# A change to a kernel

A Trainium2 kernel in Tile for eight cores. Each change is traced through the code before it is run; then its result is given, and at the end why.

## The inputs

From the reference program:

~~~python
D_MODEL = 1024
BATCH = 1
SEQ = 1024
DEPTH = 1
N_META = 16
BLOCK_Q = 128
META_PAD = BLOCK_Q - N_META
ATTN_HEADS = 8
HEAD_DIM = 64
ATTN_WIDTH = ATTN_HEADS * HEAD_DIM
CONV_GROUPS = 8
CONV_WIDTH = 512
CONV_K = 3
D_FF = 2816
NORM_EPS = 1e-6
IN_SPLITS = (ATTN_WIDTH, ATTN_WIDTH, ATTN_WIDTH, ATTN_HEADS,
             CONV_WIDTH, CONV_WIDTH, CONV_WIDTH, D_MODEL, D_MODEL)
IN_COLS = ATTN_WIDTH * 3 + ATTN_HEADS + CONV_WIDTH * 3 + D_MODEL * 2
kernel_name = "hybrid_fox_shortconv_macaron_layer"
_drawn_inputs = setup_float32
def setup_float32(seed: int = 0) -> dict:
    key = jax.random.key(0)
    ks = jax.random.split(key, 24)
    nrm = lambda k, shape, scale: jax.random.normal(k, shape, jnp.float32) * scale
    gain = lambda k: 1.0 + 0.05 * jax.random.normal(k, (DEPTH, D_MODEL), jnp.float32)
    return {
        "x": nrm(ks[0], (BATCH, SEQ, D_MODEL), 1.0),
        "meta_tokens": nrm(ks[1], (N_META, D_MODEL), 1.0),
        "w_in": nrm(ks[2], (DEPTH, D_MODEL, IN_COLS), D_MODEL ** -0.5),
        "b_forget": nrm(ks[3], (DEPTH, ATTN_HEADS), 0.1),
        "conv_w": nrm(ks[4], (DEPTH, CONV_K, CONV_WIDTH), CONV_K ** -0.5),
        "w_attn_branch": nrm(ks[5], (DEPTH, ATTN_WIDTH, D_MODEL), ATTN_WIDTH ** -0.5),
        "w_conv_branch": nrm(ks[6], (DEPTH, CONV_WIDTH, D_MODEL), CONV_WIDTH ** -0.5),
        "w_out": nrm(ks[7], (DEPTH, D_MODEL, D_MODEL), D_MODEL ** -0.5),
        "g_ffn1_pre": gain(ks[8]),
        "g_ffn1_post": gain(ks[9]),
        "w_ffn1_in": nrm(ks[10], (DEPTH, D_MODEL, 2 * D_FF), D_MODEL ** -0.5),
        "w_ffn1_out": nrm(ks[11], (DEPTH, D_FF, D_MODEL), D_FF ** -0.5),
        "g_mix_pre": gain(ks[12]),
        "g_mix_post": gain(ks[13]),
        "g_ffn2_pre": gain(ks[14]),
        "g_ffn2_post": gain(ks[15]),
        "w_ffn2_in": nrm(ks[16], (DEPTH, D_MODEL, 2 * D_FF), D_MODEL ** -0.5),
        "w_ffn2_out": nrm(ks[17], (DEPTH, D_FF, D_MODEL), D_FF ** -0.5),
    }
def setup_float32(seed=0):
    import zlib
    import numpy as np
    out = dict(_drawn_inputs(seed))
    spreads = {}
    factors = {'b_forget': 2.966, 'g_ffn2_post': 3.631}
    for name, (base, spread) in spreads.items():
        noise = np.random.default_rng([zlib.crc32(name.encode()), seed]).standard_normal(out[name].shape)
        drawn = base * np.exp(spread * noise) if base else spread * noise
        out[name] = __import__('jax').numpy.asarray(drawn.astype(out[name].dtype))
    for name, factor in factors.items():
        out[name] = (out[name] * factor).astype(out[name].dtype)
    return out
def setup_inputs():
    return {k: jnp.asarray(v).astype(jnp.bfloat16) for k, v in setup_float32(0).items()}
~~~

## The kernel

This version passes the check below. Parts that the changes do not touch are left out, as marked.

~~~python
import numpy as np
import ml_dtypes
import concourse.bass as bass
from concourse import mybir
from concourse.libnrt import PhysicalAddress, get_dma_mask_from_physical, logical_to_physical_core_id
FP = mybir.dt.float32
BF = mybir.dt.bfloat16
I32 = mybir.dt.int32
ACT = mybir.ActivationFunctionType
OP = mybir.AluOpType
AX = mybir.AxisListType
ET = mybir.EngineType
EPS = 1e-6
D = 1024
FH = 1408
NF = 11
T = 272
CHUNKS = ((0, 2), (2, 5), (5, 8), (8, 11))
# ... lines 19 to 45 left out
def kernel(tc, ins, outs):
    nc = tc.nc
    out_d = outs[0]
    pe, act, dve, pool, sp = nc.tensor, nc.scalar, nc.vector, nc.gpsimd, nc.sync
# ... lines 50 to 52 left out
    ):
        def st(shape, dt, name, tag=None, bufs=1):
            return sb.tile(shape, dt, name=name, tag=tag or name, bufs=bufs)
        def pmm(name, shape=(128, 512), dt=FP):
            return ps.tile(list(shape), dt, name=name, tag="mm", bufs=3)
        def pS(name):
            return ps.tile([128, 1024], FP, name=name, tag="S", bufs=2)
        def pT(name, shape=(128, 512), dt=FP):
            return ps.tile(list(shape), dt, name=name, tag="t", bufs=1)
# ... lines 62 to 67 left out
        mask_d = nc.inline_tensor(_masks(), name="c_mask")
        x_d = ins["x"][0]
        xt = [st([128, D], BF, "xa"), st([128, D], BF, "xb"), st([16, D], BF, "xm", "mx2")]
        sp.dma_start(out=xt[0][:], in_=x_d[bass.ds(g * 128, 128), :])
        sp.dma_start(out=xt[2][:], in_=ins["meta_tokens"][:, :])
        ident = st([128, 128], BF, "ident")
        act.dma_start(out=ident[:], in_=ident_d[:, :])
        vecs1 = st([8, 128], BF, "vecs1")
# ... lines 76 to 162 stand in the diff
        dve.memset(warm[:], 0.0)
        h = [st([128, D], FP, "h0"), st([128, D], FP, "h1")]
        OFF, NT = (0, 144, 128), (128, 128, 16)
        CS = (slice(0, 144), slice(144, 272))
        xn = st([128, 8, T], BF, "xn")
        KT = st([67, 8, 4, 128], BF, "KT")
        KM = st([67, 4, 16], BF, "KM")
        VT = st([128, 8, 256], BF, "VT")
        VM = st([16, 256], BF, "VM")
# ... lines 172 to 175 left out
        rv = {(ph, s, c): st([128, 512], BF, f"rv{ph}{s}{c}") for ph in ("f1", "mx") for s in range(2) for c in range(2)}
        shared = [KT, VT, *bsall, tlall, outbuf, rvm, *rv.values()]
        rv.update({("f2", s, c): rv["f1", s, c] for s in range(2) for c in range(2)})
        ozr = [st([128, 2, 128], BF, f"ozr{b}") for b in range(2)]
        zcr = st([128, 2, 2, 128], BF, "zcr")
# ... lines 181 to 187 stand in the diff
                sem = next(sems)
                for arm in tc.SwitchCoreId([ET.Pool], n=128):
                    ph = arm.pa.phys
                    to = PhysicalAddress.from_phys(ph ^ 1)
                    cc.remote_dma(dst, src, remote_sem=sem, pid=to.pnc, routing_id=to.rid,
                                  dma_engine_mask=get_dma_mask_from_physical(ph, ph ^ 1))
                cc.wait_inc(sem, 16, acquire=[dst])
            def bcast(dst, src):
                sem = next(sems)
                inc = cc.remote_dma_broadcast_einops(dst, src, remote_sem=sem, repeat="R p f -> S p R f")
                cc.wait_inc(sem, inc, acquire=[dst])
# ... lines 199 to 202 left out
            def quad_masks(ph, targets):
                taken, res = 0, [0] * len(targets)
# ... lines 205 to 211 left out
            def quad_send(parts, acquire):
                sem = next(sems)
                for arm in tc.SwitchCoreId([ET.Pool], n=512):
# ... lines 215 to 217 left out
                    for tp, mask in zip(targets, quad_masks(arm.pa.phys, targets)):
                        to = PhysicalAddress.from_phys(tp)
                        pcs = [([s], [bass.Dst(d, rid=to.rid, pnc=to.pnc, write_sem=sem.sem)]) for d, s in parts(r // 2)]
# ... lines 221 to 224 left out
            def spawn(delay, gen):
                item = [delay, gen]
                waiting.append(item)
                return item
            def tick():
                for item in list(waiting):
                    if item[0] > 0:
                        item[0] -= 1
                    elif next(item[1], "end") == "end":
                        waiting.remove(item)
            def finish(*items):
                for item in items:
                    if item in waiting:
                        waiting.remove(item)
                        for _ in item[1]:
# ... lines 240 to 292 stand in the diff
                n = cs.stop - cs.start
                if m == 0:
                    hid[s] = st([128, NF, n], BF, f"hid{ph}{s}", f"hid{s}")
# ... lines 296 to 302 stand in the diff
            own = {}
            pout = {}
            def proj_out(ph, s, c, nk, x, w, scale):
                if c == 0:
# ... lines 307 to 313 stand in the diff
                else:
# ... lines 315 to 382 stand in the diff
            for s in range(2):
                pool.memset(Qt[s][64:67, :, :], 1.0)
            msum = st([128, 4], FP, "msum")
            tg = [st([128, 2, 4, 128], BF, f"tg{i}") for i in range(2)]
# ... lines 387 to 390 left out
            def wsum(src, row, n, name):
                tmp = st([128, n, 8], FP, f"wt{name}", "wt", 2)
                dst = st([128, n], FP, f"ws{name}", "ws", 6)
                dve.tensor_tensor(tmp[:], src, tab[:, 8 * row:8 * row + 8].unsqueeze(1).to_broadcast([128, n, 8]), OP.mult)
                dve.tensor_reduce(dst[:], tmp[:], AX.X, OP.add)
                return dst
            def forget(s):
                parts = ((0, 128), (2, 16)) if s == 0 else ((1, 128),)
# ... lines 399 to 405 stand in the diff
                    dve.tensor_tensor(zs[0:n, 4 * i:4 * i + 4], zp[0:n, 4 * i:4 * i + 4], bfb[0:n, :], OP.add)
                for i, (t, n) in enumerate(parts):
                    act.activation(spl[0:n, 4 * i:4 * i + 4], zs[0:n, 4 * i:4 * i + 4], ACT.Softplus, scale=-1.0)
                yield
# ... lines 410 to 417 stand in the diff
                for i, (t, n) in enumerate(parts):
                    dve.tensor_copy(cum[0:n, 4 * i:4 * i + 4], cp[0:n, 8 * i + 4:8 * i + 8])
                if s == 0:
                    dve.tensor_copy(msum[:], cp[:, 8:12])
                bcast(bsall[s][:], bss[:])
                yield
# ... lines 424 to 433 left out
                aug = st([128, 8, 3], BF, f"aug{s}", "aug")
                g1 = st([128, 8], FP, f"g1{s}", "g1")
                for i, (t, n) in enumerate(parts):
                    q = slice(4 * i, 4 * i + 4)
                    dve.tensor_copy(aug[0:n, q, 0], G[0:n, q])
                    dve.tensor_tensor(g1[0:n, q], G[0:n, q], aug[0:n, q, 0], OP.subtract)
                    dve.tensor_copy(aug[0:n, q, 1], g1[0:n, q])
                    dve.tensor_tensor(aug[0:n, q, 2], g1[0:n, q], aug[0:n, q, 1], OP.subtract)
                yield
# ... lines 443 to 449 stand in the diff
                quad_send(lambda gg: [(KT[:, blk(gg)], Ks[s][:]), (VT[:, blk(gg), :], Vs[s][:])],
                          [KT[:, 0:4], VT[:, 0:4]] if s == 0 else [KT[:, 4:8], VT[:, 4:8]])
            def proj(name, w, m, cs):
# ... lines 453 to 462 stand in the diff
                    if s == 0:
                        eng(KM[0:64, 2 * m + hh, :], kp[64 * hh:64 * hh + 64, 128:144])
            def v_unit(t):
# ... lines 466 to 475 stand in the diff
                    else:
# ... lines 477 to 484 stand in the diff
                dve.tensor_tensor(ue[i][:, s, 2:130], ccs[:, 0:128], cip[:, 0:128], OP.mult)
                if s == 0:
# ... lines 487 to 496 stand in the diff
                tv = tlall[:].rearrange("p r (s x) -> p s x r", s=2)
                ha = wsum(tv[:, 0], 3, 4, "ta")
                wm_ = st([128, 4], FP, "wmt")
                dve.tensor_tensor(wm_[:], um[:], tab[:, 48:49].to_broadcast([128, 4]), OP.mult)
                dve.tensor_tensor(ha[:], ha[:], wm_[:], OP.add)
# ... lines 502 to 507 left out
                yield
                for i in range(2):
                    cy = st([128, 2, 128], BF, f"cy{i}", "cy", 2)
                    dve.tensor_scalar(cy[:], ue[i][:, :, 0:128], cw[:, i:i + 1], None, OP.mult)
                    dve.scalar_tensor_tensor(cy[:], ue[i][:, :, 1:129], cw[:, 2 + i:3 + i], cy[:], OP.mult, OP.add)
                    dve.scalar_tensor_tensor(cy[:], ue[i][:, :, 2:130], cw[:, 4 + i:5 + i], cy[:], OP.mult, OP.add)
# ... lines 514 to 551 stand in the diff
                dve.tensor_reduce(m0[b][:], ms[b][:], AX.X, OP.max)
                lsum[b] = st([128, 4, 2], FP, f"lsum{b}")
                oz[b] = st([128, 2, 128], BF, f"oz{b}")
            def att_s(b, hh):
                nb = 4 + 4 * b
                u = f"{b}{hh}"
# ... lines 558 to 566 stand in the diff
                p = st([128, 1040], BF, f"P{u}", "P", 2)
                act.activation(p[:, 0:128 * nb], S[:, 0:128 * nb], ACT.Exp, bias=nm[:], accum_out=lsum[b][:, hh, 1:2])
                act.activation(p[:, 1024:1040], ms[b][:, hh, :], ACT.Exp, bias=nm[:], accum_out=lsum[b][:, hh, 0:1])
                dve.tensor_tensor(ri[:], lsum[b][:, hh, 0:1], lsum[b][:, hh, 1:2], OP.add)
                dve.reciprocal(ri[:], ri[:])
                dve.tensor_scalar(p[:, 0:128 * nb], p[:, 0:128 * nb], ri[:], None, OP.mult)
                dve.tensor_scalar(p[:, 1024:1040], p[:, 1024:1040], ri[:], None, OP.mult)
                P[b, hh] = p
            def att_t(b, hh):
                nb = 4 + 4 * b
                u = f"{b}{hh}"
                p = P[b, hh]
                pt = st([128, 9, 128], BF, f"PT{u}", "PT", 2)
# ... lines 580 to 586 stand in the diff
                    eng(pt[:, 4 * q:4 * q + 4, :], tp[:, 0:4, :])
                    if q == 0:
                        dve.tensor_copy(pt[0:16, 8, :], tp[0:16, 4, :])
                if hh % 2 == 0:
# ... lines 591 to 611 stand in the diff
                    dve.scalar_tensor_tensor(mx[i][:], tg[i][:, b].rearrange("p m n -> p (m n)"), 1.0,
                                             br[:, 512 * i:512 * i + 512], OP.add, OP.mult)
                dve.tensor_tensor(mx[2][:], mx[0][:], mx[1][:], OP.add)
# ... lines 615 to 631 stand in the diff
            att_t(0, 2)
            att_s(1, 0)
# ... lines 634 to 650 stand in the diff
            tick()
            for i in range(2):
                for m in range(4):
# ... lines 654 to 674 stand in the diff
                    to = PhysicalAddress.from_phys(phys[0])
                    gg, half = r // 2, slice(64 * (r % 2), 64 * (r % 2) + 64)
                    blk = gg if b == 0 else 7 - gg
                    cc.remote_dma(outbuf[half, blk, :], o[half, :], remote_sem=sem, pid=to.pnc, routing_id=to.rid,
                                  dma_engine_mask=quad_masks(arm.pa.phys, [phys[0]])[0])
                    if r == 0:
                        cc.wait_inc(sem, 4 * 8, acquire=[outbuf[:, 4 * b:4 * b + 4, :]])
                        sp.dma_start(out=out_d[0][512 * b:512 * b + 512, :].rearrange("(b p) c -> p b c", p=128),
# ... lines 683 to 692 stand in the diff
~~~

## The check

Each version is built for the chip and then run in the instruction-level simulator with its race detector on. The run must end, and the outputs must be finite and agree with the reference within bounds. A version can fail by a data race, a semaphore race, a deadlock, NaN or inf, wrong values, a read of memory that it has not written, or a refusal by the build. The simulator fills memory that was never written with NaN and refuses most reads of bytes that still belong to an earlier tile. Tile gives a tile its slot at its first write; tiles of one tag take their slots in the order in which the code first writes them, while other ready work may be reordered; a deadlock over slots is found when the kernel is built.

## Change 1, to the kernel above

~~~diff
--- before.py
+++ after.py
@@ -76,87 +76,78 @@
         act.dma_start(out=vecs1[:], in_=ins["g_ffn1_pre"][0].rearrange("(k p) -> k p", p=128))
         act.preload_act_table(ACT.Silu)
         sp.dma_start(out=xt[1][:], in_=x_d[bass.ds(896 - g * 128, 128), :])
-        def load_ffn_in(name, n, chunks):
+        pend, W = {}, {}
+        last = [None]
+        def mm(*args, **kw):
+            last[0] = pe.matmul(*args, **kw)
+        def piece(key, shape, tag, src, part=None):
+            def go():
+                if key not in W:
+                    W[key] = st(shape, BF, "_".join(str(i) for i in key) if isinstance(key, tuple) else key, tag)
+                t = W[key][:] if part is None else W[key][:, part]
+                ins_ = sp.dma_start(out=t, in_=src)
+                if last[0] is not None:
+                    tc.add_manual_dep(ins_.ins, last[0].ins.name,
+                                      mybir.DependencyInfo(mybir.DependencyClass.Sync, mybir.DependencyReason.DATA))
+            pend.setdefault(key, []).append(go)
+        def load(*keys):
+            for k in keys:
+                for go in pend.pop(k):
+                    go()
+        for n, name in ((1, "w_ffn1_in"), (2, "w_ffn2_in")):
             w = ins[name][0].rearrange("(k p) c -> p k c", p=128)
-            res = []
-            for c in chunks:
-                lo, hi = CHUNKS[c]
-                pair = []
+            for c, (lo, hi) in enumerate(CHUNKS):
                 for ab in range(2):
-                    t = st([128, 8, 128 * (hi - lo)], BF, f"w{n}in{c}{ab}", f"win{c}{ab}")
-                    sp.dma_start(out=t[:], in_=w[:, :, bass.ds(f * FH + ab * 2816 + lo * 128, 128 * (hi - lo))])
-                    pair.append(t)
-                res.append(pair)
-            return res
-        def load_ffn_out(name, n, chunks, tags):
-            w = ins[name][0]
-            res = []
-            for c, (lo, hi) in enumerate(chunks):
-                t = st([128, hi - lo, D], BF, f"w{n}out{c}", tags[c])
-                sp.dma_start(out=t[:], in_=w[bass.ds(f * FH + lo * 128, 128 * (hi - lo)), :].rearrange("(k p) c -> p k c", p=128))
-                res += [t[:, k, :] for k in range(hi - lo)]
-            return res
-        def load_gain(name, tag):
-            t = st([128, D], BF, f"gb_{name}", tag)
-            sp.dma_start(out=t[:], in_=ins[name][0:1, :].to_broadcast([128, D]))
-            return t
-        w1in = load_ffn_in("w_ffn1_in", 1, range(4))
-        wm = []
-        for i, (lo, hi) in enumerate(((0, 4), (4, 8), (8, 11))):
-            t = st([128, hi - lo, 256], BF, f"wm{i}", ("tg0", "tg1", "mx0")[i])
-            sp.dma_start(out=t[:], in_=ins["w_ffn1_out"][0][bass.ds(f * FH + lo * 128, 128 * (hi - lo)), bass.ds(g * 256, 256)].rearrange("(k p) c -> p k c", p=128))
-            wm += [t[:, k, :] for k in range(hi - lo)]
-        w1out = load_ffn_out("w_ffn1_out", 1, CHUNKS, [f"wout{c}" for c in range(4)])
-        gpost = {"f1": load_gain("g_ffn1_post", "gb")}
+                    piece((f"w{n}in", c, ab), [128, 8, 128 * (hi - lo)], f"win{c}{ab}",
+                          w[:, :, bass.ds(f * FH + ab * 2816 + lo * 128, 128 * (hi - lo))])
+        KCH = {1: CHUNKS, 2: [(i, min(i + 2, NF)) for i in range(0, NF, 2)]}
+        KTAG = {1: [f"wout{c}" for c in range(4)], 2: ["wk", "wv", "wq", "wcc", "wci", "wcb"]}
+        for n, name in ((1, "w_ffn1_out"), (2, "w_ffn2_out")):
+            for c, (lo, hi) in enumerate(KCH[n]):
+                piece((f"w{n}out", c), [128, hi - lo, D], KTAG[n][c],
+                      ins[name][0][bass.ds(f * FH + lo * 128, 128 * (hi - lo)), :].rearrange("(k p) c -> p k c", p=128))
+        def wout(n, k):
+            c = [i for i, (lo, hi) in enumerate(KCH[n]) if lo <= k < hi][0]
+            return W[f"w{n}out", c][:, k - KCH[n][c][0], :]
+        WM = ((0, 4), (4, 8), (8, 11))
+        for i, (lo, hi) in enumerate(WM):
+            piece(("wm", i), [128, hi - lo, 256], ("tg0", "tg1", "mx0")[i],
+                  ins["w_ffn1_out"][0][bass.ds(f * FH + lo * 128, 128 * (hi - lo)), bass.ds(g * 256, 256)].rearrange("(k p) c -> p k c", p=128))
+        for ph, name, tag in (("f1", "g_ffn1_post", "gb"), ("mx", "g_mix_post", "xa"), ("f2", "g_ffn2_post", "xb")):
+            piece(("gpost", ph), [128, D], tag, ins[name][0:1, :].to_broadcast([128, D]))
+        wi = ins["w_in"][0].rearrange("(k p) c -> p k c", p=128)
+        for name, col, width, tag in (("wf", 1536, 4, "wf"), ("wk", 512, 256, "wk"), ("wv", 1024, 256, "wv"), ("wq", 0, 256, "wq"),
+                                      ("wcc", 2056, 256, "wcc"), ("wci", 2568, 256, "wci"), ("wcb", 1544, 256, "wcb"),
+                                      ("wga", 3080, 512, "win30"), ("wgc", 4104, 512, "win31")):
+            piece(name, [128, 8, width], tag, wi[:, :, bass.ds(f * width + col, width)])
+        mflat = mask_d[:, :, :].rearrange("m p c -> (m p) c")
+        piece("maskA", [128, 512], "maskA", mflat[bass.ds(g * 128, 128), :])
+        piece("maskB", [128, 512], "maskB", mflat[bass.ds(384 - g * 128, 128), :])
+        for name, key, tag in (("wba", "w_attn_branch", "wout0"), ("wbc", "w_conv_branch", "wout1")):
+            for i, row in ((0, f * 256), (1, 256 - f * 256)):
+                piece(name, [128, 4, 512], tag,
+                      ins[key][0][bass.ds(row, 256), bass.ds(f * 512, 512)].rearrange("(k p) c -> p k c", p=128), slice(2 * i, 2 * i + 2))
+        for i in range(2):
+            piece(("wo", i), [128, 2, D], f"wout{2 + i}",
+                  ins["w_out"][0][bass.ds(f * 512 + 256 * i, 256), :].rearrange("(k p) c -> p k c", p=128))
+        for c in range(4):
+            load(("w1in", c, 0), ("w1in", c, 1))
+        load(*[("wm", i) for i in range(3)])
+        load(*[("w1out", i) for i in range(4)])
+        load(("gpost", "f1"))
         vecs = st([22, 128], BF, "vecs")
         for i, n in enumerate(("g_mix_pre", "g_ffn2_pre")):
             sp.dma_start(out=vecs[8 * i:8 * i + 8, :], in_=ins[n][0].rearrange("(k p) -> k p", p=128))
         for j in range(3):
             sp.dma_start(out=vecs[16 + 2 * j:18 + 2 * j, :],
                          in_=ins["conv_w"][0, j, bass.ds(f * 256, 256)].rearrange("(k p) -> k p", p=128))
-        wi = ins["w_in"][0].rearrange("(k p) c -> p k c", p=128)
-        wf = st([128, 8, 4], BF, "wf")
-        sp.dma_start(out=wf[:], in_=wi[:, :, bass.ds(1536 + f * 4, 4)])
+        load("wf")
         bfb = st([128, 4], BF, "bfb")
         sp.dma_start(out=bfb[:], in_=ins["b_forget"][0:1, bass.ds(f * 4, 4)].to_broadcast([128, 4]))
         tab = st([128, 56], FP, "tab")
         sp.dma_start(out=tab[:], in_=tab_d[bass.ds(pid, 1), :].to_broadcast([128, 56]))
         tri = st([128, 128], FP, "tri")
         sp.dma_start(out=tri[:], in_=tri_d[:, :])
-        def load_win(name, col, width, per, tag=None):
-            t = st([128, 8, width], BF, name, tag)
-            sp.dma_start(out=t[:], in_=wi[:, :, bass.ds(f * per + col, width)])
-            return t
-        wk = load_win("wk", 512, 256, 256)
-        wv = load_win("wv", 1024, 256, 256)
-        wq = load_win("wq", 0, 256, 256)
-        wcc = load_win("wcc", 2056, 256, 256)
-        wci = load_win("wci", 2568, 256, 256)
-        wcb = load_win("wcb", 1544, 256, 256)
-        maskA = st([128, 512], BF, "maskA")
-        maskB = st([128, 512], BF, "maskB")
-        mflat = mask_d[:, :, :].rearrange("m p c -> (m p) c")
-        sp.dma_start(out=maskA[:], in_=mflat[bass.ds(g * 128, 128), :])
-        sp.dma_start(out=maskB[:], in_=mflat[bass.ds(384 - g * 128, 128), :])
-        w2in = load_ffn_in("w_ffn2_in", 2, range(2))
-        wga = load_win("wga", 3080, 512, 512, "win30")
-        wgc = load_win("wgc", 4104, 512, 512, "win31")
-        w2in += load_ffn_in("w_ffn2_in", 2, range(2, 3))
-        def load_branch(name, key, tag):
-            t = st([128, 4, 512], BF, name, tag)
-            for i, row in ((0, f * 256), (1, 256 - f * 256)):
-                sp.dma_start(out=t[:, 2 * i:2 * i + 2, :],
-                             in_=ins[key][0][bass.ds(row, 256), bass.ds(f * 512, 512)].rearrange("(k p) c -> p k c", p=128))
-            return t
-        wba = load_branch("wba", "w_attn_branch", "wout0")
-        wbc = load_branch("wbc", "w_conv_branch", "wout1")
-        wo = [st([128, 2, D], BF, f"wo{i}", f"wout{2 + i}") for i in range(2)]
-        for i in range(2):
-            sp.dma_start(out=wo[i][:], in_=ins["w_out"][0][bass.ds(f * 512 + 256 * i, 256), :].rearrange("(k p) c -> p k c", p=128))
-        gpost["mx"] = load_gain("g_mix_post", "xa")
-        gpost["f2"] = load_gain("g_ffn2_post", "xb")
-        w2out = load_ffn_out("w_ffn2_out", 2, [(i, min(i + 2, NF)) for i in range(0, NF, 2)], ["wk", "wv", "wq", "wcc", "wci", "wcb"])
-        w2in += load_ffn_in("w_ffn2_in", 2, range(3, 4))
         onesf = st([128, 128], FP, "onesf")
         pool.memset(onesf[:], 1.0)
         warm = st([128, 512], BF, "warm", "hid1")
@@ -181,7 +172,7 @@
         shared += [*ozr, zcr]
         with (
             tc.collective(replica_groups=[list(range(8))], shared_outs=[t[:] for t in shared], sems=32) as cc,
-            tc.manual_schedule(engines={ET.PE, ET.Activation, ET.DVE, ET.Pool}),
+            tc.manual_schedule(engines={ET.PE, ET.Activation, ET.DVE, ET.Pool, ET.SP}),
         ):
             sems = iter(cc.sems)
             def pair_send(dst, src):
@@ -240,53 +231,72 @@
                             pass
             def bc(v, n):
                 return v.unsqueeze(2).to_broadcast([128, v.shape[1], n])
-            def rstd(ss, n, mul, name):
-                w = ss.shape[1]
-                v, a, r = (st([128, w], FP, f"{i}{name}", f"nw{i}{w}", 4) for i in "var")
-                v, a, r = v[0:n, :], a[0:n, :], r[0:n, :]
-                dve.tensor_scalar(v, ss, mul ** -2 / D, EPS * mul ** -2, OP.mult, OP.add)
-                dve.tensor_scalar(a.bitcast(I32), v.bitcast(I32), 1, None, OP.logical_shift_right)
-                dve.tensor_scalar(r.bitcast(I32), a.bitcast(I32), -1.0, float(0x5F3759DF), OP.mult, OP.add)
-                for _ in range(3):
-                    dve.tensor_tensor(a, r, r, OP.mult)
-                    dve.scalar_tensor_tensor(a, a, -0.5, v, OP.mult, OP.mult)
-                    dve.scalar_tensor_tensor(r, a, 1.5, r, OP.add, OP.mult)
+            def kappa(mul):
+                return 2 / (0.703952253 ** 3 * mul)
+            def rstd(ss, n, mul, name, eng=dve):
+                v, a, r = (st([128, 1], FP, f"{i}{name}", f"nw{i}", 3)[0:n, :] for i in "var")
+                eng.tensor_scalar(v, ss[0:n, 0:1], EPS * kappa(mul) ** 2, ss[0:n, 1:2], OP.add, OP.add)
+                eng.tensor_scalar(r.bitcast(I32), v.bitcast(I32), -0.5, float(0x5F1FFFF9), OP.mult, OP.add)
+                eng.tensor_scalar(a, r, r, v, OP.mult, OP.mult)
+                eng.tensor_scalar(r, a, -2.38924456, r, OP.add, OP.mult)
+                eng.tensor_scalar(a, r, r, v, OP.mult, OP.mult)
+                eng.tensor_scalar(r, a, -3 / 0.703952253 ** 2, r, OP.add, OP.mult)
                 return r
-            def sumsq(src, n, name):
-                ss = st([128, 1], FP, f"ss{name}", "ss", 4)
-                jk = st([128, D], BF, f"jk{name}", "jk")
-                act.activation(jk[0:n, :], src, ACT.Square, accum_out=ss[0:n, :])
-                return ss[0:n, :]
-            def to_feat(xs, n, s, gain, name):
-                tp = pT(f"tp_{name}", (128, 8, 128), BF)
-                for c in range(2):
-                    for k in range(4 * c, 4 * c + 4):
-                        pe.transpose(tp[:, k, 0:n], xs[0:n, k * 128:(k + 1) * 128], ident[0:n, 0:n])
-                for c in range(2):
-                    k = slice(4 * c, 4 * c + 4)
-                    dve.tensor_tensor(xn[:, k, OFF[s]:OFF[s] + n], tp[:, k, 0:n], bc(gain[:, k], n), OP.mult)
-            def pre_norm(src, s, gain, name):
+            HALF = (slice(0, 512), slice(512, 1024))
+            def sums(name):
+                return st([128, 2], FP, f"ss{name}", "ss", 6)
+            def sumsq(ss, src, n, c, mul, name):
+                jk = st([128, 512], BF, f"jk{name}{c}", "jk", 2)
+                act.activation(jk[0:n, :], src, ACT.Square, scale=kappa(mul) / 32.0, accum_out=ss[0:n, c:c + 1])
+            def to_feat(xs, n, s, c, gain, tp):
+                k = slice(4 * c, 4 * c + 4)
+                for kk in range(4 * c, 4 * c + 4):
+                    pe.transpose(tp[:, kk, 0:n], xs[0:n, kk * 128:(kk + 1) * 128], ident[0:n, 0:n])
+                dve.tensor_tensor(xn[:, k, OFF[s]:OFF[s] + n], tp[:, k, 0:n], bc(gain[:, k], n), OP.mult)
+            def feat_tiles(name):
+                return [ps.tile([128, 8, 128], BF, name=f"tp{name}{c}", tag=("t", "mm")[c], bufs=(1, 3)[c]) for c in range(2)]
+            def pre_norm(src, s, ss, gain, name):
                 n = NT[s]
-                ss = sumsq(src, n, name)
-                yield
                 r = rstd(ss, n, 1.0, name)
                 xs = st([128, D], BF, f"xs{name}", "xs", 2)
-                dve.tensor_scalar(xs[0:n, :], src, r, None, OP.mult)
-                yield
-                to_feat(xs, n, s, gain, name)
+                for c in range(2):
+                    dve.tensor_scalar(xs[0:n, HALF[c]], src[:, HALF[c]], r, None, OP.mult)
+                yield
+                tp = feat_tiles(name)
+                for c in range(2):
+                    to_feat(xs, n, s, c, gain, tp[c])
             wp = pS("wp")
-            for i in range(16):
-                pe.matmul(wp[:, 512 * (i % 2):512 * (i % 2) + 512], warm[:, 0:128], warm[:], start=True, stop=True)
+            for i in range(11):
+                mm(wp[:, 512 * (i % 2):512 * (i % 2) + 512], warm[:, 0:128], warm[:], start=True, stop=True)
             gps = pmm("gps", (128, 1024), BF)
             pe.transpose(gps[:, 0:8], vecs1[:], ident[0:8, 0:8])
             gv1 = st([128, 8], FP, "gv1")
+            ssx = {s: sums(f"x{s}") for s in (0, 2, 1)}
+            xs0 = {s: st([128, D], BF, f"xsx{s}", ("xs", "xs", "P")[s], 2) for s in (0, 2, 1)}
+            r0 = {}
+            for s in (0, 2, 1):
+                pool.memset(ssx[s][:, 1:2], 0.0)
+            jkx = st([128, D], BF, "jkx", "mx1")
+            act.activation(jkx[:], xt[0][:], ACT.Square, scale=kappa(1.0) / 32.0, accum_out=ssx[0][:, 0:1])
+            jkm = st([16, D], BF, "jkm", "PT", 2)
+            dve.scalar_tensor_tensor(jkm[:], xt[2][:], kappa(1.0) ** 2 / D, xt[2][:], OP.mult, OP.mult, accum_out=ssx[2][0:16, 0:1])
+            act.activation(jkx[:], xt[1][:], ACT.Square, scale=kappa(1.0) / 32.0, accum_out=ssx[1][:, 0:1])
+            r0[0] = rstd(ssx[0], 128, 1.0, "x0")
+            r0[2] = rstd(ssx[2], 16, 1.0, "x2", pool)
+            r0[1] = rstd(ssx[1], 128, 1.0, "x1", pool)
+            for c in range(2):
+                dve.tensor_scalar(xs0[0][:, HALF[c]], xt[0][:, HALF[c]], r0[0], None, OP.mult)
             dve.tensor_copy(gv1[:], gps[:, 0:8])
-            for s in (0, 2):
-                for _ in pre_norm(xt[s][:], s, gv1, f"x{s}"):
-                    pass
-            inB = pre_norm(xt[1][:], 1, gv1, "x1")
+            act.mul(xs0[2][0:16, :], xt[2][:], r0[2])
+            act.mul(xs0[1][:], xt[1][:], r0[1])
+            def in_feat(s):
+                tp = feat_tiles(f"x{s}")
+                for c in range(2):
+                    to_feat(xs0[s], NT[s], s, c, gv1, tp[c])
+            in_feat(0)
+            in_feat(2)
             hid = {}
-            def ffn_in(ph, win, m, s):
+            def ffn_in(ph, n_, m, s):
                 c = [i for i, (lo, hi) in enumerate(CHUNKS) if lo <= m < hi][0]
                 o = (m - CHUNKS[c][0]) * 128
                 cs = CS[s] if ph == "f1" else slice(OFF[s], OFF[s] + 128)
@@ -296,7 +306,7 @@
                 pab = pS(f"ab{ph}{m}{s}")
                 for ab in range(2):
                     for k in range(8):
-                        pe.matmul(pab[:, 512 * ab:512 * ab + n], win[c][ab][:, k, o:o + 128], xn[:, k, cs], start=k == 0, stop=k == 7)
+                        mm(pab[:, 512 * ab:512 * ab + n], W[f"w{n_}in", c, ab][:, k, o:o + 128], xn[:, k, cs], start=k == 0, stop=k == 7)
                 sil = st([128, 144], BF, f"sil{ph}{m}{s}", "sil", 2)
                 act.activation(sil[:, 0:n], pab[:, 0:n], ACT.Silu)
                 dve.tensor_tensor(hid[s][:, m, :], sil[:, 0:n], pab[:, 512:512 + n], OP.mult)
@@ -307,7 +317,7 @@
                     pout[s] = pS(f"po{ph}{s}")
                 po = pout[s][:, 512 * c:512 * c + 512]
                 for k in range(nk):
-                    pe.matmul(po, x(k), w(k)[:, 512 * c:512 * c + 512], start=k == 0, stop=k == nk - 1)
+                    mm(po, x(k), w(k)[:, 512 * c:512 * c + 512], start=k == 0, stop=k == nk - 1)
                 o = st([128, 512], BF, f"own{ph}{s}{c}", f"own{s}{c}")
                 if c:
                     dve.tensor_scalar(o[:], po, scale, None, OP.mult)
@@ -315,68 +325,78 @@
                     act.mul(o[:], po, scale)
                 pair_send(rv[ph, s, c][:], o)
                 own[s, c] = o
-            def ffn_out(ph, wout, s, c):
-                proj_out(ph, s, c, NF, lambda k: hid[s][:, k, 0:128], lambda k: wout[k], 1.0)
-            def chain(ph, s, src, dst, mul):
+            def ffn_out(ph, n_, s, c):
+                proj_out(ph, s, c, NF, lambda k: hid[s][:, k, 0:128], lambda k: wout(n_, k), 1.0)
+            def post(ph, s, n, src, dst, mul, add, nxt):
                 y = st([128, D], BF, f"y{ph}{s}", "P", 2)
+                ss = sums(f"{ph}{s}")
                 for c in range(2):
-                    dve.tensor_tensor(y[:, 512 * c:512 * c + 512], own[s, c][:], rv[ph, s, c][:], OP.add)
-                yield from norm_add(y, 128, ph, s, src, dst, mul)
-            def norm_add(y, n, ph, s, src, dst, mul):
-                ss = sumsq(y[0:n, :], n, f"{ph}{s}")
+                    add(y, c)
+                    sumsq(ss, y[0:n, HALF[c]], n, c, mul, f"{ph}{s}")
                 yg = st([128, D], BF, f"yg{ph}{s}", "xs", 2)
-                dve.tensor_tensor(yg[0:n, :], y[0:n, :], gpost[ph][0:n, :], OP.mult)
+                dve.tensor_tensor(yg[0:n, :], y[0:n, :], W["gpost", ph][0:n, :], OP.mult)
                 yield
                 r = rstd(ss, n, mul, f"{ph}{s}")
-                dve.scalar_tensor_tensor(dst, yg[0:n, :], r, src, OP.mult, OP.add)
-                yield
+                for c in range(2):
+                    dve.scalar_tensor_tensor(dst[:, HALF[c]], yg[0:n, HALF[c]], r, src[:, HALF[c]], OP.mult, OP.add)
+                    if nxt is not None:
+                        sumsq(nxt, dst[:, HALF[c]], n, c, 1.0, f"{ph}{s}n")
+                yield
+            def pair_add(ph, s):
+                def add(y, c):
+                    dve.tensor_tensor(y[:, HALF[c]], own[s, c][:], rv[ph, s, c][:], OP.add)
+                return add
             def chain_to(ph, s, src, dst, mul, gain):
-                yield from chain(ph, s, src, dst, mul)
-                yield from pre_norm(dst, s, gain, f"{ph}{s}n")
+                ss = sums(f"{ph}{s}n")
+                yield from post(ph, s, 128, src, dst, mul, pair_add(ph, s), ss)
+                yield from pre_norm(dst, s, ss, gain, f"{ph}{s}n")
             def meta_chain(gain):
-                y = st([128, D], BF, "ym", "P", 2)
                 v = rvm[:].rearrange("p (g f) c -> p f g c", f=2)
-                dve.tensor_tensor(y[0:16, :].rearrange("p (g c) -> p g c", g=4), v[:, 0], v[:, 1], OP.add)
+                def add(y, c):
+                    gs = slice(2 * c, 2 * c + 2)
+                    dve.tensor_tensor(y[0:16, HALF[c]].rearrange("p (g c) -> p g c", g=2), v[:, 0, gs], v[:, 1, gs], OP.add)
                 hm = st([16, D], BF, "hm", "mx1")
-                yield from norm_add(y, 16, "f1", 2, xt[2][:], hm[:], 0.5)
-                yield from pre_norm(hm[:], 2, gain, "mn")
+                ss = sums("mn")
+                yield from post("f1", 2, 16, xt[2], hm, 0.5, add, ss)
+                yield from pre_norm(hm, 2, ss, gain, "mn")
+            ffn_in("f1", 1, 0, 0)
+            in_feat(1)
+            ffn_in("f1", 1, 1, 0)
             for m in range(2):
-                ffn_in("f1", w1in, m, 0)
-                next(inB, None)
-            for _ in inB:
-                pass
-            for m in range(2):
-                ffn_in("f1", w1in, m, 1)
+                ffn_in("f1", 1, m, 1)
             gps2 = pmm("gps2", (128, 1024), BF)
             for m in range(2, 5):
-                ffn_in("f1", w1in, m, 0)
+                ffn_in("f1", 1, m, 0)
             for m in range(2, 5):
-                ffn_in("f1", w1in, m, 1)
+                ffn_in("f1", 1, m, 1)
             for m in range(5, 11):
-                ffn_in("f1", w1in, m, 0)
+                ffn_in("f1", 1, m, 0)
             pe.transpose(gps2[:, 0:22], vecs[:], ident[0:22, 0:22])
             gv = st([128, 22], FP, "gv")
             dve.tensor_copy(gv[:], gps2[:, 0:22])
             gmx, gf2, cw = gv[:, 0:8], gv[:, 8:16], gv[:, 16:22]
             pm = pmm("pm")
             for k in range(NF):
-                pe.matmul(pm[0:16, 0:256], hid[0][:, k, 128:144], wm[k], start=k == 0, stop=k == NF - 1)
+                mm(pm[0:16, 0:256], hid[0][:, k, 128:144], W["wm", k // 4][:, k % 4, :], start=k == 0, stop=k == NF - 1)
             om = st([16, 256], BF, "om")
             act.copy(om[:], pm[0:16, 0:256])
             bcast(rvm[:], om[:])
             for c in range(2):
-                ffn_out("f1", w1out, 0, c)
+                ffn_out("f1", 1, 0, c)
             cm = spawn(3, meta_chain(gmx))
-            ca = spawn(4, chain_to("f1", 0, xt[0][:], h[0][:], 0.5, gmx))
+            ca = spawn(4, chain_to("f1", 0, xt[0], h[0], 0.5, gmx))
+            load("wk")
             for m in range(5, 11):
-                ffn_in("f1", w1in, m, 1)
+                ffn_in("f1", 1, m, 1)
+                load(("wv", "wq", "wcc", "wci", "wcb", "wga")[m - 5])
                 tick()
+            load("wgc")
             for c in range(2):
-                ffn_out("f1", w1out, 1, c)
+                ffn_out("f1", 1, 1, c)
                 tick()
                 tick()
             finish(cm, ca)
-            cb = spawn(4, chain_to("f1", 1, xt[1][:], h[1][:], 0.5, gmx))
+            cb = spawn(4, chain_to("f1", 1, xt[1], h[1], 0.5, gmx))
             Ks = [st([67, 4, 128], BF, f"Ks{s}") for s in range(2)]
             Vs = [st([128, 256], BF, f"Vs{s}") for s in range(2)]
             Qt = [st([67, 4, 128], BF, f"Qt{s}") for s in range(2)]
@@ -399,7 +419,7 @@
                 zp = pmm(f"zp{s}")
                 for i, (t, n) in enumerate(parts):
                     for k in range(8):
-                        pe.matmul(zp[0:n, 4 * i:4 * i + 4], xn[:, k, OFF[t]:OFF[t] + n], wf[:, k, :], start=k == 0, stop=k == 7)
+                        mm(zp[0:n, 4 * i:4 * i + 4], xn[:, k, OFF[t]:OFF[t] + n], W["wf"][:, k, :], start=k == 0, stop=k == 7)
                 zs = st([128, 8], FP, f"zs{s}", "zs")
                 spl = st([128, 8], FP, f"spl{s}", "spl")
                 for i, (t, n) in enumerate(parts):
@@ -410,8 +430,8 @@
                 yield
                 cp = pmm(f"cp{s}")
                 for i, (t, n) in enumerate(parts):
-                    pe.matmul(cp[:, 8 * i:8 * i + 4], onesf[0:n, :], spl[0:n, 4 * i:4 * i + 4], start=True, stop=True)
-                    pe.matmul(cp[0:n, 8 * i + 4:8 * i + 8], tri[0:n, 0:n], spl[0:n, 4 * i:4 * i + 4], start=True, stop=True)
+                    mm(cp[:, 8 * i:8 * i + 4], onesf[0:n, :], spl[0:n, 4 * i:4 * i + 4], start=True, stop=True)
+                    mm(cp[0:n, 8 * i + 4:8 * i + 8], tri[0:n, 0:n], spl[0:n, 4 * i:4 * i + 4], start=True, stop=True)
                 bss = st([128, 4], FP, f"bss{s}")
                 cum = st([128, 8], FP, f"cum{s}", "cum")
                 dve.tensor_copy(bss[:], cp[:, 0:4])
@@ -443,7 +463,7 @@
                 for i, (t, n) in enumerate(parts):
                     ap_ = pmm(f"augp{s}{i}")
                     for hh in range(4):
-                        pe.matmul(ap_[64:67, n * hh:n * hh + n], aug[0:n, 4 * i + hh, :], ident[0:n, 0:n], start=True, stop=True)
+                        mm(ap_[64:67, n * hh:n * hh + n], aug[0:n, 4 * i + hh, :], ident[0:n, 0:n], start=True, stop=True)
                     dst = KM if i else Ks[s]
                     dve.tensor_copy(dst[64:67, :, :], ap_[64:67, 0:4 * n].rearrange("p (h n) -> p h n", h=4))
                 blk = (lambda gg: gg) if s == 0 else (lambda gg: 7 - gg)
@@ -453,10 +473,10 @@
                 p = pmm(name)
                 n = cs.stop - cs.start
                 for k in range(8):
-                    pe.matmul(p[:, 0:n], w[:, k, m * 128:(m + 1) * 128], xn[:, k, cs], start=k == 0, stop=k == 7)
+                    mm(p[:, 0:n], w[:, k, m * 128:(m + 1) * 128], xn[:, k, cs], start=k == 0, stop=k == 7)
                 return p
             def k_unit(s, m):
-                kp = proj(f"kp{s}{m}", wk, m, CS[s])
+                kp = proj(f"kp{s}{m}", W["wk"], m, CS[s])
                 for hh in range(2):
                     eng = act.copy if hh else dve.tensor_copy
                     eng(Ks[s][0:64, 2 * m + hh, :], kp[64 * hh:64 * hh + 64, 0:128])
@@ -466,10 +486,10 @@
                 vp = pmm(f"vp{t}")
                 n = NT[t]
                 for k in range(8):
-                    pe.matmul(vp[0:n, 0:256], xn[:, k, OFF[t]:OFF[t] + n], wv[:, k, :], start=k == 0, stop=k == 7)
+                    mm(vp[0:n, 0:256], xn[:, k, OFF[t]:OFF[t] + n], W["wv"][:, k, :], start=k == 0, stop=k == 7)
                 act.copy((Vs + [VM])[t][:], vp[0:n, 0:256])
             def q_unit(s, m):
-                qp = proj(f"qp{s}{m}", wq, m, slice(OFF[s], OFF[s] + 128))
+                qp = proj(f"qp{s}{m}", W["wq"], m, slice(OFF[s], OFF[s] + 128))
                 for hh in range(2):
                     if hh:
                         act.mul(Qt[s][0:64, 2 * m + hh, :], qp[64 * hh:64 * hh + 64, 0:128], 0.125)
@@ -477,8 +497,8 @@
                         dve.tensor_scalar(Qt[s][0:64, 2 * m + hh, :], qp[64 * hh:64 * hh + 64, 0:128], 0.125, None, OP.mult)
             def conv_unit(s, i):
                 n = NT[s]
-                ccp = proj(f"ccp{s}{i}", wcc, i, CS[s])
-                cip = proj(f"cip{s}{i}", wci, i, CS[s])
+                ccp = proj(f"ccp{s}{i}", W["wcc"], i, CS[s])
+                cip = proj(f"cip{s}{i}", W["wci"], i, CS[s])
                 ccs = st([128, 144], BF, f"ccs{s}{i}", "ccs", 2)
                 w = CS[s].stop - CS[s].start
                 act.copy(ccs[:, 0:w], ccp[:, 0:w])
@@ -487,10 +507,10 @@
                     dve.tensor_tensor(um[:, 2 * i:2 * i + 2], ccs[:, 142:144], cip[:, 142:144], OP.mult)
                 dve.tensor_copy(tails[:, 4 * s + 2 * i:4 * s + 2 * i + 2], ue[i][:, s, 128:130])
                 tick()
-                cbp = proj(f"cbp{s}{i}", wcb, i, slice(OFF[s], OFF[s] + 128))
+                cbp = proj(f"cbp{s}{i}", W["wcb"], i, slice(OFF[s], OFF[s] + 128))
                 act.copy(cbs[i][:, 128 * s:128 * s + 128], cbp[:, 0:128])
             def gate_unit(s, i, m):
-                gp = proj(f"gp{i}{m}{s}", (wga, wgc)[i], m, slice(OFF[s], OFF[s] + 128))
+                gp = proj(f"gp{i}{m}{s}", (W["wga"], W["wgc"])[i], m, slice(OFF[s], OFF[s] + 128))
                 act.activation(tg[i][:, s, m, :], gp[:, 0:128], ACT.Tanh, scale=0.5)
             zc = st([128, 2, 2, 128], BF, "zc")
             def conv_out():
@@ -514,38 +534,36 @@
                     dve.tensor_tensor(zc[:, :, i, :], cy[:], cbs[i][:].rearrange("p (b n) -> p b n", b=2), OP.mult)
                     yield
                 pair_send(zcr[:], zc)
-            def mix_proj(s):
+            def mix_proj(s, loads):
                 fg = spawn(0, forget(s))
                 tick()
-                for m in range(2):
-                    k_unit(s, m)
-                    tick()
-                v_unit(s)
-                tick()
+                units = [lambda m=m: k_unit(s, m) for m in range(2)] + [lambda: v_unit(s)]
                 if s == 0:
-                    v_unit(2)
-                    tick()
-                for m in range(2):
-                    q_unit(s, m)
-                    tick()
-                for i in range(2):
-                    conv_unit(s, i)
+                    units.append(lambda: v_unit(2))
+                units += [lambda m=m: q_unit(s, m) for m in range(2)] + [lambda i=i: conv_unit(s, i) for i in range(2)]
+                for i, u in enumerate(units):
+                    load(*loads.get(i, ()))
+                    u()
                     tick()
                 return fg
-            fa = mix_proj(0)
+            fa = mix_proj(0, {2: [("w2in", 0, 0)], 4: [("w2in", 0, 1)], 6: [("w2in", 1, 0)]})
             for i in range(2):
                 for m in range(4):
                     gate_unit(0, i, m)
+                    if m == 1:
+                        load((("w2in", 1, 1), "maskA")[i])
                     tick()
+            load("maskB")
             finish(fa, cb)
-            fb = mix_proj(1)
+            fb = mix_proj(1, {0: ["wba"], 2: ["wbc"], 4: [("wo", 0)], 6: [("wo", 1)]})
+            load(("gpost", "mx"), ("gpost", "f2"))
             bcast(tlall[:], tails[:])
             co = spawn(4, conv_out())
             ms, m0, lsum, P, oz, opp = {}, {}, {}, {}, {}, {}
             def meta_scores(b):
                 mp = pmm(f"mp{b}")
                 for hh in range(4):
-                    pe.matmul(mp[:, 16 * hh:16 * hh + 16], Qt[b][:, hh, :], KM[:, hh, :], start=True, stop=True)
+                    mm(mp[:, 16 * hh:16 * hh + 16], Qt[b][:, hh, :], KM[:, hh, :], start=True, stop=True)
                 ms[b] = st([128, 4, 16], FP, f"ms{b}")
                 act.copy(ms[b][:], mp[:, 0:64].rearrange("p (u k) -> p u k", u=4))
                 m0[b] = st([128, 4], FP, f"m0{b}")
@@ -558,9 +576,9 @@
                 S = pS(f"S{u}")
                 for q in range(nb // 4):
                     masked = b == 0 or q == 1
-                    pe.matmul(S[:, 512 * q:512 * q + 512], Qt[b][:, hh, :], KT[:, 4 * q:4 * q + 4, hh, :], start=True, stop=not masked)
+                    mm(S[:, 512 * q:512 * q + 512], Qt[b][:, hh, :], KT[:, 4 * q:4 * q + 4, hh, :], start=True, stop=not masked)
                     if masked:
-                        pe.matmul(S[:, 512 * q:512 * q + 512], ident[:], (maskA, maskB)[b][:], start=False, stop=True)
+                        mm(S[:, 512 * q:512 * q + 512], ident[:], W["mask" + "AB"[b]][:], start=False, stop=True)
                 m1, nm, ri = (st([128, 1], FP, f"{i}{u}", i, 2) for i in ("m1", "nm", "ri"))
                 dve.tensor_reduce(m1[:], S[:, 0:128 * nb], AX.X, OP.max)
                 dve.tensor_scalar(nm[:], m1[:], m0[b][:, hh:hh + 1], -1.0, OP.max, OP.mult)
@@ -580,7 +598,7 @@
                 for q in range(nb // 4):
                     tp = pmm(f"ptp{u}{q}", (128, 8, 128), BF)
                     for j in range(4):
-                        pe.transpose(tp[:, j, :], p[:, (4 * q + j) * 128:(4 * q + j + 1) * 128], ident[:])
+                        last[0] = pe.transpose(tp[:, j, :], p[:, (4 * q + j) * 128:(4 * q + j + 1) * 128], ident[:])
                     if q == 0:
                         pe.transpose(tp[0:16, 4, :], p[:, 1024:1040], ident[:])
                     eng = act.copy if q else dve.tensor_copy
@@ -591,21 +609,21 @@
                     opp[b] = pT(f"op{u}")
                 at = opp[b][64 * (hh % 2):64 * (hh % 2) + 64, 0:128]
                 for kb in range(nb):
-                    pe.matmul(at, VT[:, kb, hh * 64:(hh + 1) * 64], pt[:, kb, :], start=kb == 0, stop=False)
-                pe.matmul(at, VM[:, hh * 64:(hh + 1) * 64], pt[0:16, 8, :], start=False, stop=True)
+                    mm(at, VT[:, kb, hh * 64:(hh + 1) * 64], pt[:, kb, :], start=kb == 0, stop=False)
+                mm(at, VM[:, hh * 64:(hh + 1) * 64], pt[0:16, 8, :], start=False, stop=True)
                 if hh % 2:
                     act.copy(oz[b][:, hh // 2, :], opp[b][:, 0:128])
             mxt = {}
             def branch(b):
                 br = pS(f"br{b}")
-                for i, w in enumerate((wba, wbc)):
+                for i, w in enumerate((W["wba"], W["wbc"])):
                     for m in range(4):
                         for k in range(4):
                             if i:
                                 src = zc[:, b, k, :] if k < 2 else zcr[:, b, k - 2, :]
                             else:
                                 src = oz[b][:, k, :] if k < 2 else ozr[b][:, k - 2, :]
-                            pe.matmul(br[:, 512 * i + 128 * m:512 * i + 128 * m + 128], w[:, k, m * 128:(m + 1) * 128], src,
+                            mm(br[:, 512 * i + 128 * m:512 * i + 128 * m + 128], w[:, k, m * 128:(m + 1) * 128], src,
                                       start=k == 0, stop=k == 3)
                 mx = [st([128, 512], BF if i == 2 else FP, f"mx{i}{b}", f"mx{i}") for i in range(3)]
                 for i in range(2):
@@ -615,17 +633,19 @@
                 mxt[b] = mx[2]
             def w_out(b):
                 for c in range(2):
-                    proj_out("mx", b, c, 4, lambda k: mxt[b][:, k * 128:(k + 1) * 128], lambda k: wo[k // 2][:, k % 2, :], 0.5)
+                    proj_out("mx", b, c, 4, lambda k: mxt[b][:, k * 128:(k + 1) * 128], lambda k: W["wo", k // 2][:, k % 2, :], 0.5)
             finish(fa)
             meta_scores(0)
             att_s(0, 0)
             att_s(0, 1)
+            load(("w2out", 0), ("w2out", 1))
             tick()
             att_t(0, 0)
             att_s(0, 2)
             tick()
             att_t(0, 1)
             att_s(0, 3)
+            load(("w2out", 2))
             tick()
             finish(fb)
             meta_scores(1)
@@ -634,17 +654,21 @@
             tick()
             att_t(0, 3)
             pair_send(ozr[0][:], oz[0])
+            load(("w2out", 3))
             att_s(1, 1)
             tick()
             finish(co)
             att_t(1, 0)
+            load(("w2out", 4))
             att_s(1, 2)
             att_t(1, 1)
+            load(("w2out", 5))
             branch(0)
             att_s(1, 3)
             w_out(0)
-            cA = spawn(4, chain_to("mx", 0, h[0][:], h[0][:], 1.0, gf2))
+            cA = spawn(4, chain_to("mx", 0, h[0], h[0], 1.0, gf2))
             att_t(1, 2)
+            load(("w2in", 2, 0))
             tick()
             att_t(1, 3)
             pair_send(ozr[1][:], oz[1])
@@ -654,21 +678,26 @@
                     gate_unit(1, i, m)
                     if m % 2:
                         tick()
+                if i == 0:
+                    load(("w2in", 2, 1))
             branch(1)
+            load(("w2in", 3, 0))
             finish(cA)
-            ffn_in("f2", w2in, 0, 0)
+            ffn_in("f2", 2, 0, 0)
             w_out(1)
-            cB = spawn(4, chain_to("mx", 1, h[1][:], h[1][:], 1.0, gf2))
+            cB = spawn(4, chain_to("mx", 1, h[1], h[1], 1.0, gf2))
             for m in range(1, NF):
-                ffn_in("f2", w2in, m, 0)
+                ffn_in("f2", 2, m, 0)
+                if m == 1:
+                    load(("w2in", 3, 1))
                 tick()
             for c in range(2):
-                ffn_out("f2", w2out, 0, c)
+                ffn_out("f2", 2, 0, c)
                 tick()
             finish(cB)
             def send_out(b):
                 o = st([128, D], BF, f"otok{b}", f"mx{b}")
-                yield from chain("f2", b, h[b][:], o[:], 0.5)
+                yield from post("f2", b, 128, h[b], o, 0.5, pair_add("f2", b), None)
                 sem = next(sems)
                 for arm in tc.SwitchCoreId([ET.Pool, ET.SP], n=512):
                     r, phys = mates(arm)
@@ -683,10 +712,10 @@
                                      in_=outbuf[:, 4 * b:4 * b + 4, :])
             oA = spawn(4, send_out(0))
             for m in range(NF):
-                ffn_in("f2", w2in, m, 1)
+                ffn_in("f2", 2, m, 1)
                 tick()
             for c in range(2):
-                ffn_out("f2", w2out, 1, c)
+                ffn_out("f2", 2, 1, c)
             finish(oA)
             for _ in send_out(1):
                 pass
~~~

### Trace

1. Hunks in order.
 - Weight loads become `piece(...)` closures in `pend`, emitted by `load(...)`. Tiles live in `W`; tags win*, wout*, wk..wcb, tg0/tg1/mx0, xa/xb are kept. Each late DMA gets a manual dependency on `last[0]`.
 - `manual_schedule` adds `ET.SP`.
 - `rstd`, `sumsq`, `to_feat` and `pre_norm` are rewritten. "ss" is [128,2] with 6 buffers, "nw*" has 3, "jk" is [128,512] with 2. Transposes go to one "t" and one "mm" bank.
 - The input norm is split over ACT, DVE and Pool, with scratch on "mx1", "PT", "xs" and "P".
 - `ffn_in`, `proj_out`, `ffn_out` and the projections read `W`; `chain`/`norm_add` become `post`.
 - `mix_proj` runs a unit list with loads between units. Attention and the tail get `load` calls.

2. Is every weight loaded before its first read?
 - Up front: w1in 0..3, wm 0..2, w1out 0..3, gpost f1, wf.
 - `load("wk")` precedes the m=5..10 loop, whose tuple at `m - 5` gives wv, wq, wcc, wci, wcb, wga; then wgc.
 - `mix_proj(0)` loads w2in (0,0), (0,1), (1,0) at units 2, 4, 6 of 8. The gate loop adds w2in (1,1) and maskA, then maskB.
 - `mix_proj(1)` has 7 units and loads wba, wbc, wo0, wo1 at 0, 2, 4, 6; then both gposts.
 - w2out 0..5 come in attention; w2in (2,0), (2,1), (3,0) before `ffn_in("f2", 2, 0, 0)`; (3,1) after m=1, while chunk 3 starts at m=8.
 Every key is popped once, before its reader. `for go in pend.pop(k)` emits both halves of wba and wbc into one tile.

3. Does a load overwrite a tile still to be read in trace order?
 - win30: w1in(3,0) is last read at m=10, s=1, and wga is loaded after that call. Its last use is `gate_unit(1, 0, 3)`; w2in(3,0) comes after `branch(1)`. win31 is alike.
 - wk..wcb: last read in `mix_proj(1)`; w2out starts after `att_s(0, 1)`.
 - xa, xb: read by ca and cb, finished before `load(("gpost", "mx"), ("gpost", "f2"))`.
 - wout0..3: last read in `ffn_out("f1", 1, 1, c)`, before `mix_proj(1)`.
 Tile orders each reuse behind the old tile's release.

4. Can SP, now in program order, close a cycle? Each late DMA waits for `last[0]`, a PE instruction traced earlier, and for slot releases by instructions traced earlier, as step 3 shows. PE waits only for DMAs traced before its reader. All these edges point backwards in the trace. Is the direction of `add_manual_dep(ins_.ins, last[0].ins.name, ...)` right? The matmul is earlier, and the sibling facility adds an edge "to" the instruction that goes first, so the DMA is the waiter. The omitted `reason` may have a default; the printed lines cannot show it.

5. Does the new `rstd` compute the right value? Let c = 0.703952253 and k = 2/(c³·mul). Square with scale k/32 sums to k²·mean, since 32² = 1024; the halves add in `ss[0:n, 1:2]`, so v = k²(mean+EPS).
 - The guess is `-0.5 * bits + 0x5F1FFFF9`. fp32 rounding costs tens of units in the last places of the guess, harmless.
 - The first step gives (r²v − 2.38924456)·r = −y1/c. The second gives (y1²v/c² − 3/c²)(−y1/c) = y1(3 − y1²v)/c³, which is 2/(c³√v) after the Newton step.
 - Substituting v gives mul/√(mean+EPS). The sign is positive, and the error after the second step is far below bf16.
 Both calls in `post` take the same `mul`, and `nxt` uses 1.0 as `pre_norm` does.

6. Is column 1 of `ssx` defined? `pool.memset(ssx[s][:, 1:2], 0.0)` writes it and the accumulators write column 0, on 16 partitions for s=2, where `ss[0:n]` reads 16. In `post` both halves are written for 0:n. Nothing unwritten is read.

7. Are the operands legal? Pool's rstd touches only SBUF. Pointer scalars are fp32 [n,1], in the same quadrant; the Trainium skill's Vector page says two pointer scalars must share a dtype, and r and v do. Immediates are fp32 even for the int32 view, so −0.5 survives. `act.mul(..., r0[2])` passes a [16,1] scale, which the Trainium skill's ScalarE page allows as a per-partition operand. `accum_out` of the `scalar_tensor_tensor` is an fp32 tile; its reduction being a sum fits the use, though no printed line proves it.

8. Slots and space. jkx (2048 B) shares "mx1" with hm (2048 B); jkm (2048 B) fits PT (2304 B); xs0[2] fits P (2080 B). jk stays 2048 B in all. ss gains two small slots and the three nw tags lose one each, so there is no growth.
 "xs" order: xs0[0], xs0[1], yg f12, yg f10, xs mn, xs f10n. The fifth needs yg f12, whose readers are traced in tick 5; xs mn is written in tick 6. The sixth needs yg f10, read in tick 6 and reused in tick 7. No slot is requested while its holder waits on later code. For r, three live tiles r0[0..2] meet three buffers.

9. PSUM: S takes 4 banks, mm 3, t 1, which makes 8. Could `feat_tiles` ask for "t" while `opp[b]` holds it between hh=0 and hh=1? cb finishes before attention. cA starts after `w_out(0)` with delay 4: ticks after att_t(1,2) and att_t(1,3) leave 2, four gate ticks use the rest and run two parts, and `finish(cA)` reaches the transposes after att_t(1,3). "t" is free then. The pieces of each feature block are transposed and read within the same four k indices.

10. Startup order: ACT does square xa, square xb, then scales xm and xb; DVE does jkm, rstd x0, scaling, gv1; Pool follows with x2 and x1. No engine waits for its own later work. `ffn_in("f1", 1, 0, 0)` reads columns 0:144 from `in_feat(0)` and `in_feat(2)`; `in_feat(1)` precedes the first s=1 call. The y tiles on "P" come after att_t(1,3) is traced, so P[1,2] and P[1,3] release first.

11. Collectives: `sems` is drawn in the same order on all cores and no send is added, so counts and waits stay. The added ticks in `mix_proj` only move generators earlier, identically on every core.

12. Weighing: no fault is followed to a failure. The riskiest new access is SP's late write into a recycled weight slot such as wga over w1in(3,0); `load(("wv", "wq", "wcc", "wci", "wcb", "wga")[m - 5])`, placed after `ffn_in("f1", 1, m, 1)`, closes it. Left over is builder behaviour around the manual dependency. The forecast is a pass.

Verdict before the run: it passes the check (chance of passing: 80 in 100).

### Result

The version passed the check.

## Why change 1 passed

A near version deadlocked:

~~~text
concourse.bass_interp.DeadlockException: Deadlock detected!
Tile jkx_215 (needed by I-216, InstActivation from kernel.py::280) is waiting for a slot of tag 'mx0' of pool 'sb' (bufs=1); all of that tag's slots are held by wm_2_133.
If the tiles on a line above must be live at the same time, raise bufs= for their tag or give some of them another tag.
Core 0, ins I-219, InstActivation from kernel.py::283 deadlocked waiting for instruction I-216, InstActivation from kernel.py::280 to complete in instruction I-219
Core 0, ins I-223, InstTensorScalarPtr from kernel.py::238 deadlocked waiting for instruction I-216, InstActivation from kernel.py::280 to complete in instruction I-223
[cut]
~~~

From that version to this one:

~~~diff
--- before.py
+++ after.py
@@ -277,5 +277,5 @@
             for s in (0, 2, 1):
                 pool.memset(ssx[s][:, 1:2], 0.0)
-            jkx = st([128, D], BF, "jkx", "mx0")
+            jkx = st([128, D], BF, "jkx", "mx1")
             act.activation(jkx[:], xt[0][:], ACT.Square, scale=kappa(1.0) / 32.0, accum_out=ssx[0][:, 0:1])
             jkm = st([16, D], BF, "jkm", "PT", 2)
~~~

One place that a one-word change breaks is the startup scratch `jkx`, written by the first ACT instruction of the input norm. `load(*[("wm", i) for i in range(3)])` runs earlier in the code and writes the third `wm` piece into "mx0", a tag with one slot. Its readers are the last three `pm` matmuls, k = 8 to 10, which read `hid[0]` and are traced much later. A `jkx` on "mx0" must wait for those matmuls. But `hid[0]` needs `act.activation(sil[:, 0:n], pab[:, 0:n], ACT.Silu)`, which ACT, on a manual schedule, reaches only after the `jkx` square. That is a cycle.

The near version is exactly this: `jkx_215` waits for a slot of 'mx0' held by `wm_2_133`. The second square I-219 and I-223, which likely is the first `rstd` instruction, wait for I-216.

Here `jkx = st([128, D], BF, "jkx", "mx1")` is, in the printed lines, the first tile written under "mx1". `hm`, the next, is written in `meta_chain` after both squares, and `mx[1]` follows. "mx2" is also taken early, by `xm`. Rules: one slot per tag at `bufs=1` and first writes in code order, from the stated Tile rules and the message. The build finds such a deadlock, so it yields no program for a chip. Chip behaviour of the passing version: not run.

The trace in hindsight. The forecast was right. One statement of step 11 is false, without effect on the verdict: `mix_proj` gains no ticks. The old code also ticked once after `fg = spawn(0, forget(s))` and once after every unit, the two `conv_unit` calls included, since the last `tick()` is an unchanged line of the diff; that is 9 ticks for s = 0 and 8 for s = 1 in both versions, besides those inside `conv_unit`. Step 10's remark that the y tiles on "P" come after `att_t(1, 3)` holds only for the phases "mx" and "f2"; those of "f1" are written before attention. Step 8 decided the slot question by placing `jkx` on "mx1" with `hm`, but it compared only bytes there; it did not say that the third `wm` tile already fills "mx0" until the `pm` matmul. Step 10's "No engine waits for its own later work" is true, yet it was asserted without that slot test. Step 12 named a different riskiest access, wga over w1in(3,0). The pass settles the doubts of step 4 about the omitted `reason` and the edge's direction as far as the build and simulator go, and step 7's guess that `accum_out` sums.

To carry over. When scratch for an early instruction of an in-order engine borrows a one-slot tag, check which tile was first written under that tag before it, and whether that tile's last reader needs later work of the same engine.
